# A change to a kernel

A Trainium2 kernel in Tile. Each change is traced through the code before it is run; then its result is given, and at the end why.

## The inputs

From the reference program:

~~~python
D_MODEL = 1024
BATCH = 1
SEQ = 512
DEPTH = 2
GRID_W = 64
CTX_LEN = 256
EPS = 1e-6
N_Q_HEADS = 8
N_KV_HEADS = 2
HEAD_DIM = 64
Q_PER_KV = N_Q_HEADS // N_KV_HEADS
ATTN_WIDTH = N_Q_HEADS * HEAD_DIM
KV_WIDTH = N_KV_HEADS * HEAD_DIM
Q_BLOCK = 128
ROPE_THETA = 10000.0
POOL_WINDOWS = (2, 4, 8, 16)
POOL_GROUP = 128
POOL_WIDTH = POOL_GROUP * len(POOL_WINDOWS)
SG_GROUPS = 4
SG_GROUP_WIDTH = 128
SG_CHUNK = 128
SG_WIDTH = SG_GROUPS * SG_GROUP_WIDTH
CONV_WIDTH = 512
CONV_K = 3
EVEN_IN = ATTN_WIDTH + 2 * KV_WIDTH + POOL_WIDTH
ODD_IN = 2 * SG_WIDTH + 3 * CONV_WIDTH
MIX_WIDTH = ATTN_WIDTH + POOL_WIDTH
N_GROUPS = 4
EXPERTS_PER_GROUP = 4
N_EXPERTS = N_GROUPS * EXPERTS_PER_GROUP
TOP_K = 2
D_EXPERT = 256
kernel_name = 'hybrid_diffusion_attn_pool_sgmlp_conv_hmoe'
~~~

The reference program's inputs, by name, type and shape:

~~~text
x: float32 [1, 512, 1024]
c: float32 [1, 1024]
ctx: float32 [1, 256, 1024]
c_ctx: float32 [1024]
mod_w: float32 [2, 1024, 6144]
mod_b: float32 [2, 6144]
norm1_g: float32 [2, 1024]
norm2_g: float32 [2, 1024]
even_w_in: float32 [1, 1024, 1280]
q_gain: float32 [1, 64]
k_gain: float32 [1, 64]
pool_w: float32 [1, 4, 128, 128]
pool_scale: float32 [1, 512]
even_w_out: float32 [1, 1024, 1024]
odd_w_in: float32 [1, 1024, 2560]
sg_gain: float32 [1, 4, 128]
sg_w: float32 [1, 4, 128, 128]
sg_b: float32 [1, 4, 128]
conv_w: float32 [1, 3, 1, 512]
odd_w_out: float32 [1, 1024, 1024]
router_g_w: float32 [2, 1024, 4]
router_g_b: float32 [2, 4]
router_e_w: float32 [2, 1024, 16]
router_e_b: float32 [2, 16]
w_gate: float32 [2, 16, 1024, 256]
w_up: float32 [2, 16, 1024, 256]
w_down: float32 [2, 16, 256, 1024]
~~~

## The kernel

This version passes the check below. Parts that the changes do not touch are left out, as marked.

~~~python
from contextlib import ExitStack
import numpy as np
import concourse.bass as bass
import concourse.bacc as bacc
import concourse.tile as tile
from concourse import mybir
from concourse.bass_utils import run_bass_kernel_spmd
F32 = mybir.dt.float32
F32R = mybir.dt.float32r
BF16 = mybir.dt.bfloat16
I32 = mybir.dt.int32
AF = mybir.ActivationFunctionType
ALU = mybir.AluOpType
AX = mybir.AxisListType
PSUM = bass.MemoryType.PSUM
ENG = mybir.EngineType
D = 1024
SEQ = 512
CTX = 256
NT = SEQ // 128
KT = D // 128
NH = 8
HD = 64
NKEY = CTX + SEQ
NKC = NKEY // 128
NE = 16
DE = 256
CAP = 128
# ... lines 29 to 35 stand in the diff
        out[name] = (o, n)
        o += n
    return out, o
C_COLS, C_N = _layout([("ident", 128), ("jsel", 4), ("jrow", 4), ("iota", 129), ("tri", 128), ("pcol", 1),
                       ("rc", 256), ("rs", 256), ("inv", 64), ("xid", NX), ("p2", 64)])
C_FIRST = 136
V_COLS, V_N = _layout([("c", 16), ("n1", 16), ("psc", 4), ("sgg", 4), ("cw", 12),
                       ("qg", 64), ("qgs", 64), ("kg", 64), ("kgs", 64), ("rb", 40),
                       ("bsh", 16), ("bsc", 16)])
def shape_constants():
    a = np.zeros((128, C_N), np.float32)
    def put(name, v):
        o, n = C_COLS[name]
# ... lines 49 to 55 stand in the diff
    pos = np.arange(SEQ)
    rows = (pos // 64).astype(np.float32)[:, None] * inv
    cols = (pos % 64).astype(np.float32)[:, None] * inv
    rc = np.concatenate([np.cos(rows), np.cos(rows), np.cos(cols), np.cos(cols)], 1).astype(np.float32)
    rs = np.concatenate([-np.sin(rows), np.sin(rows), -np.sin(cols), np.sin(cols)], 1).astype(np.float32)
    put("rc", rc.reshape(NT, 128, 64).transpose(1, 0, 2).reshape(128, 256))
# ... lines 62 to 64 left out
    for g, w in enumerate(WINS):
        lo = np.clip(t - w // 2, 0, SEQ)
# ... lines 67 to 72 left out
    js = np.zeros((128, 2, 2), np.float32)
# ... lines 74 to 84 left out
    def put(name, v):
        o, n = V_COLS[name]
        a[:, o:o + n] = v
# ... lines 88 to 102 left out
def lay_out(i):
# ... lines 104 to 124 left out
    out["woe"] = dense(f["even_w_out"][0], 0, D, 512, 4)
    out["wodd"] = dense(f["odd_w_in"][0], 0, 2560, 512, 4)
    out["woo"] = dense(f["odd_w_out"][0], 0, D, 512, 4)
    out["poolw"] = f["pool_w"][0].transpose(1, 0, 2).reshape(128, 512)
    out["sgw"] = f["sg_w"][0].transpose(2, 0, 1).reshape(128, 512)
    out["sgb"] = np.broadcast_to(f["sg_b"].reshape(1, 512), (128, 512))
# ... lines 131 to 138 stand in the diff
CUT, SQ, G2Q = (0, 640), (1,), 1
WE, WR, WS = (32, 20), (0, 0, 20), (12, 24)
RAW1, RAW2, RAW3 = 4, 6, 1
# ... lines 142 to 149 stand in the diff
FLY, FLY0 = 2, 15
AH, G2, G3 = 3, 2, 4
PL = SEQ + 16
class Builder:
    def __init__(self, tc, ins, out):
        self.tc, self.nc, self.i, self.out = tc, tc.nc, ins, out
# ... lines 156 to 161 left out
    def C(self, name, lo=0, hi=None):
        o, n = C_COLS[name]
        if o < C_FIRST:
            return self.cst0[:, o + lo:o + (n if hi is None else hi)]
        o -= C_FIRST
        return self.cst[:, o + lo:o + (n if hi is None else hi)]
    def V(self, name, lo=0, hi=None):
        o, n = V_COLS[name]
        return self.vec[:, o + lo:o + (n if hi is None else hi)]
    def pool(self, es, name, bufs=1, **kw):
        return es.enter_context(self.tc.tile_pool(name=name, bufs=bufs, reuse_waits="tile", **kw))
# ... lines 173 to 212 left out
    def raw(self, src, pool=None):
        t = (pool or self.rawp).tile([128, 2048], F32, name="raw")
        self.last_load = self.nc.sync.dma_start(t, src).ins
        return t
    def raw_any(self, src):
# ... lines 218 to 228 left out
        if len(self.flight) > FLY and self.nraw > FLY0:
            self.tc.add_manual_dep(self.last_load, self.flight[-1 - FLY].name,
                                   mybir.DependencyInfo(mybir.DependencyClass.Sync, mybir.DependencyReason.DATA),
                                   reason="few loads in flight")
        if GATE <= self.nraw <= RAW1 + RAW2 + RAW3 + 2:
            self.tc.add_manual_dep(self.last_load, self.gather[1].name,
# ... lines 235 to 237 left out
    def split(self, src):
        nc = self.nc
        hi = self.wsp.tile([128, 1024], F32R, name="wh")
        lo = self.wsp.tile([128, 1024], F32R, name="wl")
        self.last_hi = nc.scalar.copy(hi, src).ins
        nc.vector.tensor_tensor(lo, src, hi.bitcast(F32), op=ALU.subtract)
        return hi, lo
    def split_to(self, hi, lo, src):
        nc = self.nc
        nc.scalar.copy(hi, src)
        nc.vector.tensor_tensor(lo, src, hi.bitcast(F32), op=ALU.subtract)
# ... lines 249 to 264 left out
    def in_turn(self):
        prev = []
        def link(ins):
            if prev:
                self.tc.add_manual_dep(ins, prev[-1].name,
# ... lines 270 to 273 left out
    def in_turn_with(self, ins, before):
        self.tc.add_manual_dep(ins, before.name,
                               mybir.DependencyInfo(mybir.DependencyClass.NoSync, mybir.DependencyReason.DATA),
                               reason="in turn")
    def rsqrt(self, out, ss, n):
        for ins in self.rsqrt_steps(out, ss, n):
            pass
        return ins
    def setup(self):
# ... lines 283 to 291 left out
        self.ident = self.C("ident")
        self.ones_b = k.tile([128, 128], BF16, name="ones_b")
        nc.vector.memset(self.ones_b, 1.0)
        self.tri_b = k.tile([128, 128], BF16, name="tri_b")
        self.sc = k.tile([128, 16], F32, name="silu_c")
        nc.scalar.activation(self.sc, self.V("c"), AF.Silu)
        self.ada = self.adap.tile([128, 512], F32, name="ada")
        nc.vector.memset(self.ada, 0.0)
        self.rw = k.tile([128, 2, KT * 20], F32, name="rw")
        self.s1 = [k.tile([128, KT, 2], F32, name=f"s1_{l}") for l in range(2)]
# ... lines 302 to 310 stand in the diff
        self.bc = {}
    def table(self, func):
        t = self.sm.tile([128, 1], F32, name="tbl", bufs=1)
        self.nc.scalar.activation(t, self.ident[:, 0:1], func)
    def warm(self, n, after=None, sync=False, out=None):
        kind = mybir.DependencyClass.Sync if sync else mybir.DependencyClass.NoSync
        for _ in range(n):
            m = self.nc.tensor.matmul(self.ada if out is None else out, self.ones_b, self.ones_b[:, None, :].to_broadcast([128, 4, 128]),
                                      start=True, stop=True).ins
            if after is not None:
                self.tc.add_manual_dep(m, after.name, mybir.DependencyInfo(kind, mybir.DependencyReason.DATA),
                                       reason="clock")
                after = None
# ... lines 324 to 353 left out
    def ahead(self, loads, n=2):
# ... lines 355 to 396 left out
        ps = self.ada[:, 32:52]
        for kt in range(KT):
            nc.tensor.matmul(ps, col[:, kt // 4, kt % 4:kt % 4 + 1].to_broadcast([128, 128]), rw[:, kt // 4, kt % 4],
                             start=(kt == 0), stop=(kt == KT - 1))
        nc.vector.tensor_tensor(self.cb[l], ps, self.V("rb", 20 * l, 20 * l + 20), op=ALU.add)
# ... lines 402 to 405 left out
        def load(G, hf, kp):
            src = self.i["modw"][l, G, 2 * kp:2 * kp + 2, :, hf * 1024:(hf + 1) * 1024]
            return self.raw(src.rearrange("k p n -> p k n")).rearrange("p (k n) -> p k n", k=2)
# ... lines 409 to 411 left out
                nc.tensor.matmul(self.ada[r:r + 1], self.C("iota", 1, 2), acc[:, j * 512:(j + 1) * 512],
                                 start=True, stop=True, tile_position=(0, r))
# ... lines 414 to 425 left out
                acc = self.ad.tile([128, 1024], F32, name="acc", bufs=2)
# ... lines 427 to 437 left out
        for _ in range(LAG):
# ... lines 439 to 441 left out
    def back_end(self, l, G, n2=None):
# ... lines 443 to 450 left out
        nc.gpsimd.dma_start(self.rowd[l, G - 1], row.rearrange("(j r) n -> j r n", r=32)[:, 0])
        self.router_parts(l, row, 2 if G == 1 else 0)
    def bcasts(self, eng=None):
        for nm in ("g1", "s2", "sh2"):
# ... lines 455 to 461 stand in the diff
    def row_ss(self, s, pool, nm="junk", bufs=1):
        ss = self.sm.tile([128, 1], F32, name="ss", bufs=4)
        junk = pool.tile([128, D], BF16, name=nm, bufs=bufs)
        self.last_sq = self.nc.scalar.activation(junk, s, AF.Square, accum_out=ss).ins
        return ss
    def row_rstd(self, s, pool, nm="junk", bufs=1):
# ... lines 468 to 476 left out
        for _ in range(4):
# ... lines 478 to 487 left out
    def mod_T(self, xns, l, m, hi, lo, kt, ps, tmp, act=False, after=None):
# ... lines 489 to 502 left out
    def chunk(self, w, c, nk):
        per = nk // 2
        h, l = self.split(w[:, c * 1024:(c + 1) * 1024])
        h, l = (v.rearrange("p (k n) -> p k n", k=per) for v in (h, l))
        return [(c * per + k, h[:, k], l[:, k]) for k in range(per)]
# ... lines 508 to 510 left out
    def mm3(self, out, ah, al, bh, bl, start, stop):
        t = self.nc.tensor
        t.matmul(out, ah, bh, start=start, stop=False, skip_group_check=True)
        t.matmul(out, ah, bl, start=False, stop=False, skip_group_check=True)
        t.matmul(out, al, bh, start=False, stop=stop, skip_group_check=True)
    def dense_tok(self, raws, aT, pp, toks=range(NT)):
        outs = {t: pp.tile([128, 512], F32, name="acc", bufs=self.nacc) for t in toks}
# ... lines 518 to 527 left out
        outs = [pp.tile([128, 512], F32, name="acc", bufs=self.nacc) for _ in range(4)]
# ... lines 529 to 546 left out
    def even_mixer(self):
        nc, tc, i = self.nc, self.tc, self.i
        with ExitStack() as es:
# ... lines 550 to 555 left out
            with ExitStack() as e1:
# ... lines 557 to 562 left out
                qs = [pp.tile([128, 512], F32, name="acc", bufs=4) for _ in range(NT)]
                with ExitStack() as e2:
                    X = self.pool(e2, "ev_x")
                    cx = X.tile([128, 2, D], F32, name="cx")
                    wkv = X.tile([128, 2048], F32, name="wkv")
                    with ExitStack() as e3:
# ... lines 569 to 571 left out
                        wq = [self.raw(i["wq"][0, 0])]
                        m += [self.front_load(0, f) for f in range(1, 4)]
                        wq.append(self.raw(i["wq"][0, 1]))
                        nc.sync.dma_start(cx, i["ctx"].rearrange("(t p) d -> p t d", p=128))
                        self.late_loads()
                        xns = self.normed([self.h[:, t] for t in range(NT)], N)
                        with tc.issue_after(self.last_sq):
# ... lines 579 to 585 stand in the diff
                                self.mm3(out[t] if isinstance(out, list) else out[:, t], xh[:, kt, sl], xl[:, kt, sl], h, l,
                                         start(t), kt == KT - 1)
# ... lines 588 to 591 left out
                        def T(f):
                            for kt in (2 * f, 2 * f + 1):
                                self.mod_T(xns, 0, 0, xh, xl, kt, pp.tile([128, 512], F32, name="tr"), N,
                                           after=self.last_hi if kt == 0 else None)
# ... lines 596 to 622 left out
                    ps = [pp.tile([128, 512], F32, name="acc", bufs=4) for _ in range(4)]
# ... lines 624 to 671 left out
                            pt = self.rawp.tile([128, 2048], F32, name="raw")
# ... lines 673 to 759 left out
                sp = pp.tile([128, 1024], F32, name="sp", bufs=2)
# ... lines 761 to 766 left out
                st["last"] = nc.vector.tensor_reduce(mx, sp[:, :NKEY], axis=AX.X, op=ALU.max).ins
# ... lines 768 to 782 left out
                    tp = pp.tile([128, 512], F32, name="tp", bufs=2)[:, :384].rearrange("p (c n) -> p c n", c=3)
# ... lines 784 to 788 left out
            def values(h, tt):
                kv = h // 4
                ph, pl = st.pop(("p", h, tt))
                po = pp.tile([128, 512], F32, name="po")
                for c in range(NKC):
                    nc.tensor.matmul(po[:, :256], vst[:, c, kv], ph[:, c], start=(c == 0), stop=False)
                    nc.tensor.matmul(po[:, :256], vst[:, c, kv], pl[:, c], start=False, stop=(c == NKC - 1))
                os = S.tile([128, 256], F32, name="os")
                nc.scalar.copy(os, po[:, :256])
                ri = self.sm.tile([128, 2], F32, name="ri", bufs=4)
                nc.vector.reciprocal(ri, st.pop(("sm", h, tt)))
                ov = po[:, 256:256 + 2 * HD].rearrange("p (t d) -> p t d", t=2)
                for t2 in range(2):
                    nc.tensor.matmul(ov[:, t2], os[:, t2 * 128:(t2 + 1) * 128], self.C("p2"), start=True, stop=True)
                if h % 2 == 0:
                    st["otm"] = S.tile([128, 2, 2, HD], F32, name="otm")
                otm = st["otm"]
                nc.vector.tensor_tensor(otm[:, :, h % 2], ov, ri[:, :, None].to_broadcast([128, 2, HD]), op=ALU.mult)
                if h % 2:
                    p3 = pp.tile([128, 512], F32, name="po")[:, :256]
                    for t2 in range(2):
                        nc.tensor.transpose(p3[:, t2 * 128:(t2 + 1) * 128], otm[:, t2].rearrange("p a d -> p (a d)"), self.ident)
                    ts = slice(tt * 256, (tt + 1) * 256)
                    self.split_to(self.mixhead[:, 0, h // 2, ts], self.mixhead[:, 1, h // 2, ts], p3)
# ... lines 813 to 852 left out
        ps = pp.tile([128, 512], F32, name="po")
# ... lines 854 to 938 left out
        t = self.opp.tile([128, 1024], F32, name="sp", bufs=2)
        return [t[:, 0:512], t[:, 512:1024]]
    def op_load(self, wname, half):
        ws = {c: self.raw(self.i[wname][half, c]) for c in (1, 0)}
        return [lambda c=c, c2=c2: [(4 * c + k, h, lo) for k, h, lo in self.chunk(ws[c], c2, 4)] for c, c2 in self.ORDER]
    def op_proj(self, outs, ch, toks, kfirst, klast):
        for kt, h, lo in ch:
            m = (self.mixhead if kt < 4 else self.mixpool)[:, :, kt % 4]
            for t in toks:
                sl = slice(t * 128, (t + 1) * 128)
                self.mm3(outs[t], m[:, 0, sl], m[:, 1, sl], h, lo, kt == kfirst, kt == klast)
    def op_begin(self, wname):
        self.y0 = self.op_acc() + self.op_acc()
        self.opw = self.op_load(wname, 0)
        self.op_proj(self.y0, self.opw[0](), range(NT), 4, 3)
# ... lines 954 to 967 stand in the diff
            self.op_begin(wname)
        with ExitStack() as es:
            S = self.pool(es, f"op{l}")
# ... lines 971 to 975 left out
            def logits(src, half, dst):
                ps = pp.tile([128, 512], F32, name="tp", bufs=2).rearrange("p (k n) -> p k n", k=4)
# ... lines 978 to 981 left out
                def products():
                    for k4 in range(4):
                        kt = 4 * half + k4
                        m = nc.tensor.matmul(dst, tT[:, k4], rw[:, kt], start=False, stop=(kt == KT - 1),
                                             skip_group_check=True)
                    return m.ins
                return products
            def scaled(t, half):
                cs = slice(half * 512, (half + 1) * 512)
                if not half:
                    us[t] = S.tile([128, D], F32, name="u", bufs=3)
                return nc.vector.tensor_tensor(us[t][:, cs], self.h[:, t, cs], self.bc["s2"][:, cs], op=ALU.mult).ins
            def update(y, t, half):
                cs = slice(half * 512, (half + 1) * 512)
                z = S.tile([128, 512], F32, name="yo", bufs=2)
                nc.vector.tensor_tensor(z, y, self.bc["g1"][:, cs], op=ALU.mult)
                (nc.gpsimd if half == 0 else nc.vector).tensor_tensor(self.h[:, t, cs], self.h[:, t, cs], z, op=ALU.add)
                last = scaled(t, half) if half or t < 2 else None
                junk = S.tile([128, 512], BF16, name="junk")
                nc.scalar.activation(junk, self.h[:, t, cs], AF.Square, accum_out=ssq[:, half, t:t + 1])
                if half:
                    nc.scalar.dma_start(accv[t], self.h[:, t])
                return last
# ... lines 1005 to 1065 left out
            rb = {}
            for t in (2, 3):
                for ch in late:
                    proj(yb, ch, (t,), 2, 5)
                if t == 2:
                    last = update(yb[t], t, 1)
# ... lines 1072 to 1081 left out
            with tc.issue_after(last_rs):
                for t in (2, 3):
                    lgs(t, rb[t])
    def moe(self, l):
        nc = self.nc
        with ExitStack() as es:
# ... lines 1088 to 1101 stand in the diff
        nc = self.nc
        v = nc.vector
        T3 = lambda nm: R.tile([128, NT, 4], F32, name=nm)
        T2 = lambda nm: R.tile([128, NT], F32, name=nm)
        T4 = lambda nm, dt=F32: R.tile([128, NT, 4, 4], dt, name=nm)
# ... lines 1107 to 1113 stand in the diff
            n = 4 - d
            last = 5 * (n - 1) + 1
            v.tensor_tensor(bt[:, :, d:d + last:5], e[:, :, d:4], e[:, :, 0:n], op=ALU.is_gt)
            v.tensor_tensor(bt[:, :, 4 * d:4 * d + last:5], e[:, :, 0:n], e[:, :, d:4], op=ALU.is_ge)
        rk = R.tile([128, NT, 5, 4], F32, name="rk")
        v.tensor_reduce(rk.rearrange("p t g e -> p (t g) e"), bt.rearrange("p a (i j) -> p a i j", j=4), axis=AX.X, op=ALU.add)
# ... lines 1120 to 1125 left out
        A = f(Ab)
        pos = pp.tile([128, 512], F32, name="hp")[:, :(NT + 1) * NE].rearrange("p (t e) -> p t e", e=NE)
        for t in range(NT + 1):
            for s in range(t):
                m = nc.tensor.matmul(pos[:, t], self.ones_b, A[:, s], start=(s == 0), stop=(t == NT and s == NT - 1))
# ... lines 1131 to 1137 stand in the diff
        yield pa, rec, cnt
        g = self.lg[:, :, 0:4]
        ev = self.lg[:, :, 4:20].rearrange("p t (g e) -> p t g e", g=4)
        v.scalar_tensor_tensor(E1, re, 0.0, gb, op0=ALU.is_equal, op1=ALU.mult)
        v.scalar_tensor_tensor(E2, re, 1.0, gb, op0=ALU.is_equal, op1=ALU.mult)
        gmx, eg = T2("gmx"), T3("eg")
        v.tensor_reduce(gmx, g, axis=AX.X, op=ALU.max)
# ... lines 1145 to 1156 left out
        v.tensor_reduce(gs, eg, axis=AX.X, op=ALU.add)
        w1, w2, den, Wt, tmpw = T2("w1"), T2("w2"), T2("den"), T4("Wt"), T4("tmpw")
        v.scalar_tensor_tensor(den, ex, 1.0, gs, op0=ALU.add, op1=ALU.mult)
        v.reciprocal(w1, den)
        v.tensor_tensor(w2, w1, ex, op=ALU.mult)
        v.tensor_tensor(f(Wt), f(E1), bE(w1), op=ALU.mult)
# ... lines 1163 to 1173 stand in the diff
        cnt = tb["cnt"]
        nb = R.tile([128, NE], F32, name="nb")
        tmp = R.tile([128, NE], F32, name="nbt")
        v.tensor_scalar(nb, cnt, 128.0, None, op0=ALU.is_gt)
        for th in (256.0, 384.0):
            v.tensor_scalar(tmp, cnt, th, None, op0=ALU.is_gt)
            v.tensor_tensor(nb, nb, tmp, op=ALU.add)
        cs = R.tile([128, 2, 9 + NE], F32, name="cs")
# ... lines 1182 to 1194 left out
        v.tensor_tensor(off, xid, cb[:, None, 0:NE].to_broadcast([128, NX, NE]), op=ALU.subtract)
        v.tensor_scalar(off, off, -128.0, -128.0, op0=ALU.mult, op1=ALU.add)
        xe = R.tile([128, NX], F32, name="xe")
        v.tensor_tensor(selt, selx, self.C("iota", 0, NE)[:, None, :].to_broadcast([128, NX, NE]), op=ALU.mult)
        v.tensor_reduce(xe, selt, axis=AX.X, op=ALU.add)
# ... lines 1200 to 1217 stand in the diff
        with self.nc.allow_low_precision(reason="integers"):
# ... lines 1219 to 1228 stand in the diff
        rt = self.route(R, pp)
# ... lines 1230 to 1392 stand in the diff
        px = R.tile([128, NT, NE], F32, name="px")
        v.tensor_tensor(px, tb["pa"], tb["off"][:, x, None, :].to_broadcast([128, NT, NE]), op=ALU.add)
        v.tensor_tensor(px, px, tb["selx"][:, x, None, :].to_broadcast([128, NT, NE]), op=ALU.mult)
# ... lines 1396 to 1413 stand in the diff
            m, o = (256.0, l * NE * 256 + c * 128) if c < 2 else (128.0, l * NE * 128)
            v.scalar_tensor_tensor(wi[:, c:c + 1], tb["xe"][:, x:x + 1], m, pc, op0=ALU.mult, op1=ALU.add)
            v.tensor_scalar(wi[:, c:c + 1], wi[:, c:c + 1], float(o), None, op0=ALU.add)
        wii = R.tile([128, 3], I32, name="wii" + tag)
        v.tensor_copy(wii, wi)
        def load():
            ws = []
            for c in range(3):
                t = self.raw2.tile([128, 2048], F32, name="raw")
                src = self.i["wgu"] if c < 2 else self.i["wdn"]
                nc.gpsimd.indirect_dma_start(out=t, out_offset=None, in_=src,
                                             in_offset=bass.IndirectOffsetOnAxis(ap=wii[:, c:c + 1], axis=0),
# ... lines 1426 to 1432 stand in the diff
            tb["nx"][0:1, 0:1], engines=list(mybir.ALL_ENGINES), min_val=0, max_val=NX,
            skip_runtime_bounds_check_because="the number of further blocks")
# ... lines 1435 to 1447 stand in the diff
    arrays = lay_out(inputs)
    nc = bacc.Bacc("TRN2", target_bir_lowering=False, num_devices=1)
    ins = {n: nc.dram_tensor(n, arrays[n].shape, mybir.dt.from_np(arrays[n].dtype), kind="ExternalInput").ap()
           for n in NAMES}
    out = nc.dram_tensor("out", (SEQ, D), F32, kind="ExternalOutput").ap()
# ... lines 1453 to 1456 left out
~~~

## The check

Each version is built for the chip and then run in the instruction-level simulator with its race detector on. The run must end, and the outputs must be finite and agree with the reference within bounds. A version can fail by a data race, a semaphore race, a deadlock, NaN or inf, wrong values, a read of memory that it has not written, or a refusal by the build. The simulator fills memory that was never written with NaN and refuses most reads of bytes that still belong to an earlier tile. Tile gives a tile its slot at its first write; tiles of one tag take their slots in the order in which the code first writes them, while other ready work may be reordered; a deadlock over slots is found when the kernel is built.

## Change 1, to the kernel above

~~~diff
--- before.py
+++ after.py
@@ -29,7 +29,9 @@
 EPS = 1e-6
 WINS = (2, 4, 8, 16)
 NX = 7
-OOB = 4096.0
+HALF = D // 2
+ORD = [4 * (u % 4) + u // 4 for u in range(NE)]
+OOB = 8192.0
 def _layout(cols):
     out, o = {}, 0
     for name, n in cols:
@@ -49,7 +51,7 @@
         a[:, o:o + n] = v
     put("ident", np.eye(128))
     put("iota", np.arange(129)[None, :])
-    put("tri", np.triu(np.ones((128, 128)), 1))
+    put("tri", np.triu(np.ones((128, 128))))
     put("pcol", np.arange(128)[:, None])
     half = HD // 2
     inv = (np.float32(10000.0) ** (-np.arange(0, half, 2, dtype=np.float32) / np.float32(half))).astype(np.float32)
@@ -131,8 +133,8 @@
     rw = np.concatenate([f["router_g_w"], f["router_e_w"]], 2)
     out["rw"] = rw.reshape(2, KT, 128, 20).transpose(0, 2, 1, 3).reshape(2, 128, KT * 20)
     gu = np.stack([f["w_gate"], f["w_up"]], 3)
-    gu = gu.reshape(2, NE, 2, 4, 128, 2, DE).transpose(0, 1, 2, 4, 3, 5, 6)
-    out["wgu"] = gu.reshape(2 * NE * 2 * 128, 4 * 2 * DE)
+    gu = gu.reshape(2, NE, 2, 4, 128, 2, 2, DE // 2).transpose(0, 1, 2, 4, 3, 6, 5, 7)
+    out["wgu"] = np.ascontiguousarray(gu).reshape(2 * NE * 2 * 128, 4 * 2 * DE)
     wd = f["w_down"].reshape(2, NE, 2, 128, D).transpose(0, 1, 3, 2, 4)
     out["wdn"] = wd.reshape(2 * NE * 128, 2 * D)
     return {k: np.ascontiguousarray(v) for k, v in out.items()}
@@ -142,8 +144,7 @@
 STRAIGHT = (2, 0)
 CTX_ACT = True
 GATE = 13
-NAT = ((4, 0), (4, 0))
-YS, GB = 2, 3
+YS, GB = 3, 4
 AHD, LAG = 1, 1
 TK = (13, 14, 15, 17, 18, 19, 21, 22, 23, 25, 26, 27, 29, 30, 31, 33, 34, 36)
 FN, FD = 4, 7
@@ -302,9 +303,11 @@
         self.sh1 = [k.tile([128, KT, 2], F32, name=f"sh1_{l}") for l in range(2)]
         self.recI = k.tile([128, NT, 2], BF16, name="recI")
         for t in range(NT):
-            nc.gpsimd.memset(self.recI[:, t, 0:1], 128.0 * t - OOB)
-        self.oob = k.tile([128, 2], BF16, name="oob")
-        nc.gpsimd.memset(self.oob, OOB / 256)
+            nc.gpsimd.memset(self.recI[:, t, 0:1], 256.0 * t - OOB)
+        self.oob = k.tile([128, 5], BF16, name="oob")
+        nc.gpsimd.memset(self.oob, 0.0)
+        nc.gpsimd.memset(self.oob[0:1, 0:1], OOB)
+        nc.gpsimd.memset(self.oob[64:65, 0:1], 1.0)
         self.gather = {}
         self.cb = [k.tile([128, 20], F32, name=f"cb{l}") for l in range(2)]
         self.rowd = self.dr.tile([2, 2, 4, 512], F32, name="rowd")
@@ -455,7 +458,7 @@
             self.bcast(nm, self.bcp, eng)
     def bcast(self, nm, pool, eng=None):
         t = pool.tile([128, D], F32, name="bc_" + nm)
-        G, j = {"g1": (0, 0), "sh2": (0, 2), "s2": (1, 0), "g2": (1, 2)}[nm]
+        G, j = {"g1": (0, 0), "sh2": (0, 2), "s2": (1, 0)}[nm]
         src = self.rowd[self.l, G:G + 1, j:j + 2].rearrange("a j n -> a (j n)")
         (eng or self.nc.gpsimd).dma_start(t, src.to_broadcast([128, D]))
         self.bc[nm] = t
@@ -579,7 +582,7 @@
                             nc.scalar.dma_start(self.cst, i["cst"][:, C_FIRST:])
                             self.table(AF.Exp)
                         nc.gpsimd.tensor_copy(self.tri_b, self.C("tri"))
-                        nc.gpsimd.tensor_copy(self.recI[:, :, 1], self.C("pcol").to_broadcast([128, NT]))
+                        nc.gpsimd.tensor_scalar(self.recI[:, :, 1], self.C("pcol").to_broadcast([128, NT]), 2.0, None, op0=ALU.mult)
                         def mm(out, kt, h, l, start):
                             for t in range(NT):
                                 sl = slice(t * 128, (t + 1) * 128)
@@ -954,14 +957,16 @@
     def out_proj(self, wname, l):
         nc, tc = self.nc, self.tc
         R = self.R
-        self.td = self.dr.tile([SEQ, D], F32, name=f"td{l}")
-        self.acc = self.out if l == 1 else self.dr.tile([SEQ, D], F32, name="hd")
-        tdv = self.td.rearrange("(t p) d -> t p d", p=128)
-        accv = self.acc.rearrange("(t p) d -> t p d", p=128)
+        self.td = self.dr.tile([2 * SEQ, HALF], F32, name=f"td{l}")
+        self.acc = self.out.rearrange("s (h d) -> (s h) d", h=2) if l == 1 else self.dr.tile([2 * SEQ, HALF], F32, name="hd")
+        tdv = self.td.rearrange("(t p h) d -> t p (h d)", p=128, h=2)
+        accv = self.acc.rearrange("(t p h) d -> t p (h d)", p=128, h=2)
         self.lg = R.tile([128, NT, 20], F32, name="lg")
         self.bt = R.tile([128, NT * 5, 16], F32, name="bt")
         nc.gpsimd.memset(self.bt, 0.0)
-        self.bcast("g2", R, nc.scalar if G2Q else nc.gpsimd)
+        g2 = self.bc["g2"] = R.tile([128, HALF], F32, name="bc_g2")
+        for j in range(2):
+            (nc.scalar if G2Q else nc.gpsimd).dma_start(g2[64 * j:64 * j + 64], self.rowd[l, 1, 2 + j:3 + j].to_broadcast([64, HALF]))
         rw = self.rw[:, l].rearrange("p (k n) -> p k n", k=KT)
         if l:
             self.opp = self.pool(self.mx, "op_ps", space=PSUM)
@@ -1088,14 +1093,19 @@
             R = self.R = self.pool(es, f"mt{l}")
             self.raw3 = self.pool(es, f"raw3_{l}", bufs=RAW3) if RAW3 else None
             self.nraw = 0
-            self.gbuf = [R.tile([128, D], F32, name=f"gath{j}") for j in range(GB)]
+            self.gbuf = [R.tile([128, 2, HALF], F32, name=f"gath{j}") for j in range(GB)]
             for g in self.gbuf:
-                nc.scalar.activation(g, self.h[:, 0], AF.Copy, scale=0.0)
+                nc.scalar.activation(g.rearrange("p b d -> p (b d)"), self.h[:, 0], AF.Copy, scale=0.0)
+            self.ys = [R.tile([128, 2, HALF], F32, name=f"ys{j}") for j in range(YS)]
+            for y in self.ys:
+                nc.gpsimd.memset(y, 0.0)
+            self.added = {}
             self.experts(l, es)
             if l == 0:
-                accv = self.acc.rearrange("(t p) d -> t p d", p=128)
+                accv = self.acc.rearrange("(t p h) d -> t p (h d)", p=128, h=2)
                 for t in range(NT):
                     ld = nc.sync.dma_start(self.h[:, t], accv[t]).ins
+                    self.behind_adds(ld)
                     if not t:
                         self.h_load = ld
     def route(self, R, pp):
@@ -1107,7 +1117,8 @@
         f = lambda z: z.rearrange("p t g e -> p t (g e)")
         bE = lambda ap: ap[:, :, None].to_broadcast([128, NT, NE])
         tE = lambda z: z.rearrange("p t e -> p e t")
-        rec = R.tile([128, NE, NT, 3], BF16, name="rec")
+        rec = R.tile([128, NE, NT, 5], BF16, name="rec")
+        nc.gpsimd.tensor_copy(rec[:, :, :, 0:2], self.recI[:, None].to_broadcast([128, NE, NT, 2]))
         bt = self.bt
         e = self.lg.rearrange("p t (g e) -> p (t g) e", e=4)
         for d in range(1, 4):
@@ -1131,7 +1142,7 @@
             if t < NT:
                 nc.tensor.matmul(pos[:, t], self.tri_b, A[:, t], start=(t == 0), stop=True)
         pa = R.tile([128, NT, NE], F32, name="pa")
-        v.scalar_tensor_tensor(pa, pos[:, 0:NT], 1.0, A, op0=ALU.add, op1=ALU.mult)
+        v.tensor_tensor(pa, pos[:, 0:NT], A, op=ALU.mult)
         cnt = R.tile([128, NE], F32, name="cnt")
         v.tensor_copy(cnt, pos[:, NT])
         self.warm(WR[1], m.ins)
@@ -1163,11 +1174,11 @@
         v.tensor_tensor(f(tmpw), f(E2), bE(w2), op=ALU.mult)
         v.tensor_tensor(Wt, Wt, tmpw, op=ALU.add)
         wr, wq = R.tile([128, NE, NT], F32, name="wr"), R.tile([128, NE, NT], F32, name="wq")
-        v.tensor_copy(rec[:, :, :, 0], tE(f(Wt)))
-        v.tensor_tensor(wr, tE(f(Wt)), rec[:, :, :, 0], op=ALU.subtract)
-        v.tensor_copy(rec[:, :, :, 1], wr)
-        v.tensor_tensor(wq, wr, rec[:, :, :, 1], op=ALU.subtract)
-        v.tensor_copy(rec[:, :, :, 2], wq)
+        v.tensor_copy(rec[:, :, :, 2], tE(f(Wt)))
+        v.tensor_tensor(wr, tE(f(Wt)), rec[:, :, :, 2], op=ALU.subtract)
+        v.tensor_copy(rec[:, :, :, 3], wr)
+        v.tensor_tensor(wq, wr, rec[:, :, :, 3], op=ALU.subtract)
+        v.tensor_copy(rec[:, :, :, 4], wq)
         yield
     def route_extra(self, R, tb):
         nc, v = self.nc, self.nc.vector
@@ -1200,18 +1211,18 @@
         nx = R.tile([1, 1], I32, name="nx")
         v.tensor_copy(nx, cs[0:1, 0, 8 + NE:9 + NE])
         tb.update(selx=selx, off=off, xe=xe, nx=nx)
-    def onehot(self, pos, pool, eng):
-        oh = pool.tile([128, NT, 128], BF16, name="oh")
-        eng.tensor_tensor(oh, self.C("iota", 1, 129)[:, None, :].to_broadcast([128, NT, 128]),
-                          pos[:, :, None].to_broadcast([128, NT, 128]), op=ALU.is_equal)
-        return oh
-    def slots(self, oh, rec, ps):
+    def onehot(self, pos, b, pool):
+        oh = pool.tile([128, NT, 2, 64], BF16, name="oh", bufs=4)
+        io = self.C("iota", 1 + 64 * b, 65 + 64 * b)
+        self.nc.vector.tensor_tensor(oh, io[:, None, None, :].to_broadcast([128, NT, 2, 64]),
+                                     pos[:, :, None, None].to_broadcast([128, NT, 2, 64]), op=ALU.is_equal)
+        return oh.rearrange("p t h s -> p t (h s)")
+    def slots(self, oh, rec, ps, ids=True):
+        n = ps.shape[-1]
+        if ids:
+            self.nc.tensor.matmul(ps, self.tri_b, self.oob[:, :n], start=True, stop=False)
         for t in range(NT):
-            self.nc.tensor.matmul(ps, oh[:, t], rec[:, t], start=(t == 0), stop=(t == NT - 1))
-    def slot_ids(self, oh, ps):
-        self.nc.tensor.matmul(ps, self.ones_b, self.oob, start=True, stop=False)
-        for t in range(NT):
-            m = self.nc.tensor.matmul(ps, oh[:, t], self.recI[:, t], start=False, stop=(t == NT - 1))
+            m = self.nc.tensor.matmul(ps, oh[:, t], rec[:, t], start=(t == 0 and not ids), stop=(t == NT - 1))
         return m.ins
     def decode_idx(self, ps, n, R, tag):
         idx = R.tile([128, n], I32, name="idx" + tag)
@@ -1219,10 +1230,10 @@
             return idx, self.nc.vector.tensor_reduce(idx, ps[:, :, 0:2], axis=AX.X, op=ALU.add).ins
     def decode_w(self, ps, n, R, tag):
         w = R.tile([128, n], F32, name="w" + tag)
-        self.nc.vector.tensor_reduce(w, ps[:, :, 2:5], axis=AX.X, op=ALU.add)
+        self.nc.vector.tensor_reduce(w, ps, axis=AX.X, op=ALU.add)
         return w
     def experts(self, l, es):
-        nc = self.nc
+        nc, tc = self.nc, self.tc
         R = self.R
         S = self.pool(es, f"mo{l}", bufs=2)
         pp = self.pool(es, f"mop{l}", space=PSUM)
@@ -1230,163 +1241,197 @@
         pa, rec, cnt = next(rt)
         tb = dict(pa=pa, rec=rec, cnt=cnt)
         gui, dni = self.i["wgu"], self.i["wdn"]
-        ids, ws_, th, ws = {}, {}, {}, {}
+        ids, ws_, th, ws, gu, nrows = {}, {}, {}, {}, {}, {}
         def table(n):
-            return pp.tile([128, 512], F32, name="hp")[:, :n * 5].rearrange("p (e c) -> p e c", c=5)
+            return pp.tile([128, 512], F32, name="hp")[:, :n * 10].rearrange("p (e c) -> p e c", c=5)
         def group(a, b):
             sp = table(b - a)
-            for e in range(a, b):
-                oh = self.onehot(pa[:, :, e], S, nc.vector)
-                self.slot_ids(oh, sp[:, e - a, 0:2])
-                self.slots(oh, rec[:, e], sp[:, e - a, 2:5])
-            idx, _ = self.decode_idx(sp, b - a, R, str(a))
-            w = self.decode_w(sp, b - a, R, str(a))
-            for e in range(a, b):
-                ids[e], ws_[e] = idx[:, e - a:e - a + 1], w[:, e - a:e - a + 1]
+            for u in range(a, b):
+                for k in range(2):
+                    self.slots(self.onehot(pa[:, :, ORD[u]], k, S), rec[:, ORD[u]], sp[:, 2 * (u - a) + k])
+            n = 2 * (b - a)
+            idx, _ = self.decode_idx(sp, n, R, str(a))
+            w = self.decode_w(sp[:, :, 2:5], n, R, str(a))
+            for u in range(a, b):
+                for k in range(2):
+                    j = 2 * (u - a) + k
+                    ids[u, k], ws_[u, k] = idx[:, j:j + 1], w[:, j:j + 1]
         def first_group():
             sp = table(2)
-            ohs = []
-            for e in range(2):
-                ohs.append(self.onehot(pa[:, :, e], S, nc.vector))
-                m = self.slot_ids(ohs[e], sp[:, e, 0:2])
-                ids[e], last = self.decode_idx(sp[:, e:e + 1], 1, R, f"f{e}")
-                self.rows(e, ids[e])
-                if e:
-                    self.warm(WR[2], m)
-                    th.update({n: self.unit_a(n, S, pp) for n in range(2)})
-            with self.tc.issue_after(last):
+            ohs = {}
+            for k in range(2):
+                for u in range(2):
+                    j = 2 * u + k
+                    ohs[u, k] = oh = self.onehot(pa[:, :, ORD[u]], k, S)
+                    m = self.slots(oh, rec[:, ORD[u], :, 0:2], sp[:, j, 0:2])
+                    ids[u, k], last = self.decode_idx(sp[:, j:j + 1], 1, R, f"f{j}")
+                    self.rows(u, k, ids[u, k])
+                    if k == 0 and u:
+                        self.warm(WR[2], m)
+                        th.update({(n, 0): self.unit_t(n, 0, S, pp) for n in range(2)})
+            with tc.issue_after(last):
                 next(rt)
-            for e in range(2):
-                self.slots(ohs[e], rec[:, e], sp[:, e, 2:5])
-                ws_[e] = self.decode_w(sp[:, e:e + 1], 1, R, f"f{e}")
+            for u in range(2):
+                for k in range(2):
+                    j = 2 * u + k
+                    self.slots(ohs[u, k], rec[:, ORD[u], :, 2:5], sp[:, j, 2:5], False)
+            w = self.decode_w(sp[:, :, 2:5], 4, R, "f")
+            for u in range(2):
+                for k in range(2):
+                    ws_[u, k] = w[:, 2 * u + k:2 * u + k + 1]
             return last
-        def load(e):
-            if e >= NE:
-                return xload[e - NE]()
-            le = l * NE + e
+        def load(u):
+            if u >= NE:
+                return xload[u - NE]()
+            le = l * NE + ORD[u]
             ws = [self.raw_any(gui[(le * 2 + c) * 128:(le * 2 + c + 1) * 128]) for c in range(2)]
             ws.append(self.raw_any(dni[le * 128:(le + 1) * 128]))
             return ws
+        def counts():
+            c = R.tile([1, NE], I32, name="cnti")
+            nc.vector.tensor_copy(c.rearrange("p (a b) -> p a b", a=4), cnt[0:1].rearrange("p (b a) -> p a b", a=4))
+            regs = []
+            for u in range(0, NE, 4):
+                _, r = nc.values_load_multi_w_load_instructions(
+                    c[0:1, u:u + 4], engines=[ENG.PE, ENG.Activation, ENG.DVE], min_val=0, max_val=SEQ,
+                    skip_runtime_bounds_check_because="numbers of tokens")
+                regs += r
+            return regs
         nst = STRAIGHT[l]
         n = NE + nst
         xload = {}
         last = first_group()
         ahead = 2
         ws[0] = load(0)
-        with self.tc.issue_after(last):
-            gu = {0: self.gu_first(th[0], ws[0], S, pp)}
+        with tc.issue_after(last):
+            gu[0] = self.gu_new(pp)
+            self.gu_half(gu[0], th[0, 0], ws[0], 0)
+            self.gu_half(gu[0], th.pop((0, 0)), ws[0], 1)
         for u in range(n):
             if u + 1 < n:
                 ws[u + 1] = load(u + 1)
             if u == 0:
-                with self.tc.issue_after(last):
-                    self.gu_second(gu[u], th[u], ws[u])
+                with tc.issue_after(last):
+                    regs = counts()
                 group(2, 6)
-            else:
-                self.gu_second(gu[u], th[u], ws[u])
             if u == G2:
                 group(6, 10)
             if u == G3:
                 group(10, 16)
             if u == 5:
-                with self.tc.issue_after(last):
+                with tc.issue_after(last):
                     self.route_extra(R, tb)
             if u == 6:
                 for x in range(nst):
-                    (ids[NE + x], ws_[NE + x]), xload[x] = self.extra_tables(l, x, tb, S, pp, str(x))
+                    (ids[NE + x, 0], ids[NE + x, 1]), (ws_[NE + x, 0], ws_[NE + x, 1]), xload[x] = self.extra_tables(l, x, tb, S, pp, str(x))
             while ahead < min(n, u + AH + 1):
-                self.rows(ahead, ids[ahead])
+                for k in range(2):
+                    self.rows(ahead, k, ids[ahead, k])
                 ahead += 1
             if u + 2 < n:
-                th[u + 2] = self.unit_a(u + 2, S, pp)
+                th[u + 2, 0] = self.unit_t(u + 2, 0, S, pp)
             if u + 1 < n:
-                gu[u + 1] = self.gu_first(th[u + 1], ws[u + 1], S, pp)
-            self.down(gu.pop(u), ids[u], ws_[u], ws.pop(u), S, pp, self.gather[ahead - 1])
+                gu[u + 1] = self.gu_new(pp)
+                self.gu_half(gu[u + 1], th[u + 1, 0], ws[u + 1], 0)
+            hf = self.hidden(gu.pop(u), S, pp)
+            def rest():
+                if u + 1 < n:
+                    self.gu_half(gu[u + 1], th[u + 1, 0], ws[u + 1], 1)
+            def one():
+                self.down(hf, u, 0, ws_[u, 0], ws[u], pp)
+            def both():
+                t1 = self.unit_t(u, 1, S, pp)
+                one()
+                g1 = self.gu_new(pp)
+                self.gu_half(g1, t1, ws[u], 0)
+                self.gu_half(g1, t1, ws[u], 1)
+                rest()
+                h1 = self.hidden(g1, S, pp)
+                self.down(h1, u, 1, ws_[u, 1], ws[u], pp)
+            if u < NE:
+                with tc.If(regs[u] > 64) as cmp:
+                    both()
+                with cmp.Else():
+                    one()
+                    rest()
+            else:
+                both()
+            th.pop((u + 1, 0), None)
+            ws.pop(u)
+            for k in range(2):
+                self.add_rows(u, k, ids[u, k], self.gather[ahead - 1])
         if l == 0:
             self.pre = [self.raws("wodd", g) for g in (1, 2)]
         self.extras(l, tb, S, pp, nst)
-    def rows(self, n, idx):
-        self.gather[n] = self.nc.gpsimd.indirect_dma_start(out=self.gbuf[n % len(self.gbuf)], out_offset=None,
+    def rows(self, u, k, idx):
+        self.gather[u] = self.nc.gpsimd.indirect_dma_start(out=self.gbuf[u % len(self.gbuf)][:, k], out_offset=None,
                                                            in_=self.td,
                                                            in_offset=bass.IndirectOffsetOnAxis(ap=idx, axis=0),
-                                                           bounds_check=SEQ - 1, oob_is_err=False).ins
-    def unit_a(self, n, S, pp):
-        nc = self.nc
-        g = self.gbuf[n % len(self.gbuf)]
-        ks = KT - NAT[self.l][0]
-        th = S.tile([128, ks, 128], F32R, name="th")
-        tl = S.tile([128, ks, 128], F32R, name="tl")
-        tf = S.tile([128, NAT[self.l][0], 128], F32, name="tf")
-        for a in range(2):
-            tp = pp.tile([128, 4, 128], F32, name="tp", bufs=2)
-            for k4 in range(4):
-                kt = 4 * a + k4
-                nc.tensor.transpose(tp[:, k4], g[:, kt * 128:(kt + 1) * 128], self.ident)
-            n = min(max(ks - 4 * a, 0), 4)
-            if n:
-                self.split_to(th[:, 4 * a:4 * a + n], tl[:, 4 * a:4 * a + n], tp[:, :n])
-            if n < 4:
-                nc.scalar.copy(tf[:, 4 * a + n - ks:4 * a + 4 - ks], tp[:, n:])
-        return th, tl, tf
-    def gu_first(self, tht, ws, S, pp):
-        gu = pp.tile([128, 2, DE], F32, name="gu", bufs=2)
-        self.gu_half(gu, tht, ws, 0)
-        return gu
-    def gu_second(self, gu, tht, ws):
-        self.gu_half(gu, tht, ws, 1)
-    def gu_half(self, gu, tht, ws, c):
-        th, tl, tf = tht
-        ks = KT - NAT[self.l][0]
-        guf = gu.rearrange("p a b -> p (a b)")
-        for c2 in range(2):
-            kt = 4 * c + 2 * c2
-            if kt < ks:
-                for k4, h, lo in self.chunk(ws[c], c2, 4):
-                    kt = 4 * c + k4
-                    self.mm3(guf, th[:, kt], tl[:, kt], h, lo, kt == 0, kt == KT - 1)
-            else:
-                for a in range(2):
-                    self.nc.tensor.matmul(guf, tf[:, kt + a - ks], ws[c][:, (2 * c2 + a) * 512:(2 * c2 + a + 1) * 512],
-                                          start=False, stop=(kt + a == KT - 1), skip_group_check=True)
-    def down(self, gu, idx, w, ws, S, pp, after=None):
-        nc = self.nc
-        sg = S.tile([128, DE], F32, name="sg")
-        nc.scalar.activation(sg, gu[:, 0], AF.Silu)
-        hm = S.tile([128, DE], F32, name="hm")
-        nc.vector.tensor_tensor(hm, gu[:, 1], sg, op=ALU.mult)
-        hp = pp.tile([128, 512], F32, name="hp")[:, :256].rearrange("p (a b) -> p a b", a=2)
+                                                           bounds_check=2 * SEQ - 1, oob_is_err=False).ins
+    def unit_t(self, u, k, S, pp):
+        nc = self.nc
+        g = self.gbuf[u % len(self.gbuf)]
+        tp = pp.tile([128, 4, 128], F32, name="tp", bufs=2)
+        for c in range(4):
+            nc.tensor.transpose(tp[:, c], g[:, k, c * 128:(c + 1) * 128], self.ident)
+        tf = S.tile([128, 4, 128], F32, name="tf", bufs=3)
+        nc.scalar.copy(tf[:, 0:2], tp[:, 0:2])
+        nc.vector.tensor_copy(tf[:, 2:4], tp[:, 2:4])
+        return tf
+    def gu_new(self, pp):
+        return pp.tile([128, DE], F32, name="gu", bufs=2)
+    def gu_half(self, gu, tf, ws, c):
+        for k4 in range(4):
+            for j in range(2):
+                self.nc.tensor.matmul(gu[64 * j:64 * j + 64], tf[:, k4, 64 * c:64 * c + 64],
+                                      ws[c][:, k4 * 512 + j * 256:k4 * 512 + j * 256 + 256],
+                                      start=(c == k4 == 0), stop=(c == 1 and k4 == 3), tile_position=(0, 64 * j),
+                                      skip_group_check=True)
+    def hidden(self, gu, S, pp):
+        nc = self.nc
+        sg = S.tile([128, 128], F32, name="sg")
+        nc.scalar.activation(sg, gu[:, 0:128], AF.Silu)
+        hm = S.tile([128, 128], F32, name="hm")
+        nc.vector.tensor_tensor(hm, gu[:, 128:256], sg, op=ALU.mult)
+        hp = pp.tile([128, 512], F32, name="hp")[:, :128]
+        nc.tensor.transpose(hp, hm, self.ident)
+        hf = S.tile([128, 128], F32, name="hf")
+        nc.scalar.copy(hf, hp)
+        return hf
+    def down(self, hf, u, k, w, ws, pp):
+        nc = self.nc
+        yp = pp.tile([128, HALF], F32, name="yp", bufs=2)
         for j in range(2):
-            nc.tensor.transpose(hp[:, j], hm[:, j * 128:(j + 1) * 128], self.ident)
-        js = 2 - NAT[self.l][1]
-        if js:
-            hh = S.tile([128, js, 128], F32R, name="hh")
-            hl = S.tile([128, js, 128], F32R, name="hl")
-            self.split_to(hh, hl, hp[:, :js])
-        if NAT[self.l][1]:
-            hf = S.tile([128, NAT[self.l][1], 128], F32, name="hf")
-            nc.scalar.copy(hf, hp[:, js:])
-        ys = S.tile([128, D], F32, name="ys", bufs=YS)
-        yp = [pp.tile([128, 512], F32, name="yp", bufs=2) for _ in range(2)]
-        for j in range(2):
-            if j < js:
-                h, lo = self.split(ws[2][:, j * 1024:(j + 1) * 1024])
             for c in range(2):
-                cs = slice(c * 512, (c + 1) * 512)
-                if j < js:
-                    self.mm3(yp[c], hh[:, j], hl[:, j], h[:, cs], lo[:, cs], j == 0, j == 1)
+                nc.tensor.matmul(yp[64 * c:64 * c + 64], hf[:, 64 * j:64 * j + 64],
+                                 ws[2][:, j * 1024 + c * 512:j * 1024 + c * 512 + 512],
+                                 start=(j == 0), stop=(j == 1), tile_position=(0, 64 * c), skip_group_check=True)
+        nc.vector.scalar_tensor_tensor(self.ys[u % len(self.ys)][:, k], yp, w, self.bc["g2"], op0=ALU.mult, op1=ALU.mult)
+    def add_rows(self, u, k, idx, after=None):
+        tc = self.tc
+        s = self.nc.gpsimd.indirect_dma_start(out=self.acc, out_offset=bass.IndirectOffsetOnAxis(ap=idx, axis=0),
+                                              in_=self.ys[u % len(self.ys)][:, k], in_offset=None,
+                                              bounds_check=2 * SEQ - 1, oob_is_err=False, compute_op=ALU.add).ins
+        if after is not None:
+            tc.add_manual_dep(s, after.name, mybir.DependencyInfo(mybir.DependencyClass.NoSync, mybir.DependencyReason.DATA),
+                              reason="gathers first")
+        if u < NE:
+            g = u % 4
+            for (v, kk), o in self.added.items():
+                if v == u or v % 4 != g:
+                    tc.declare_no_dep(s, o.name, reason="other rows")
                 else:
-                    nc.tensor.matmul(yp[c], hf[:, j - js], ws[2][:, j * 1024 + c * 512:j * 1024 + c * 512 + 512],
-                                     start=(j == 0), stop=(j == 1), skip_group_check=True)
-        for c in range(2):
-            cs = slice(c * 512, (c + 1) * 512)
-            nc.vector.scalar_tensor_tensor(ys[:, cs], yp[c], w, self.bc["g2"][:, cs], op0=ALU.mult, op1=ALU.mult)
-        s = nc.gpsimd.indirect_dma_start(out=self.acc, out_offset=bass.IndirectOffsetOnAxis(ap=idx, axis=0),
-                                         in_=ys, in_offset=None, bounds_check=SEQ - 1, oob_is_err=False,
-                                         compute_op=ALU.add).ins
-        if after is not None:
-            self.tc.add_manual_dep(s, after.name,
-                                   mybir.DependencyInfo(mybir.DependencyClass.NoSync, mybir.DependencyReason.DATA),
-                                   reason="gathers first")
+                    self.wait_for(s, o)
+        else:
+            self.behind_adds(s)
+        self.added[u, k] = s
+    def wait_for(self, ins, before):
+        self.tc.add_manual_dep(ins, before.name,
+                               mybir.DependencyInfo(mybir.DependencyClass.Sync, mybir.DependencyReason.DATA),
+                               reason="the same rows")
+    def behind_adds(self, ins):
+        for o in self.added.values():
+            self.wait_for(ins, o)
     def extra_tables(self, l, x, tb, S, pp, tag):
         nc, v = self.nc, self.nc.vector
         R = self.R
@@ -1396,18 +1441,18 @@
         pos = R.tile([128, NT], F32, name="posx")
         v.tensor_reduce(pos, px, axis=AX.X, op=ALU.add)
         rx = R.tile([128, NT, 3, NE], F32, name="rx")
-        v.tensor_tensor(rx, tb["rec"].rearrange("p e t c -> p t c e"),
+        v.tensor_tensor(rx, tb["rec"][:, :, :, 2:5].rearrange("p e t c -> p t c e"),
                         tb["selx"][:, x, None, None, :].to_broadcast([128, NT, 3, NE]), op=ALU.mult)
         rr = R.tile([128, NT, 3], F32, name="rr")
         v.tensor_reduce(rr, rx, axis=AX.X, op=ALU.add)
-        rb = R.tile([128, NT, 3], BF16, name="rrb")
-        v.tensor_copy(rb, rr)
-        sp = pp.tile([128, 512], F32, name="hp")[:, :5].rearrange("p (e c) -> p e c", c=5)
-        oh = self.onehot(pos, S, v)
-        self.slot_ids(oh, sp[:, 0, 0:2])
-        self.slots(oh, rb, sp[:, 0, 2:5])
-        idx, _ = self.decode_idx(sp, 1, R, "x" + tag)
-        w = self.decode_w(sp, 1, R, "x" + tag)
+        rb = R.tile([128, NT, 5], BF16, name="rrb")
+        v.tensor_copy(rb[:, :, 2:5], rr)
+        v.tensor_copy(rb[:, :, 0:2], self.recI)
+        sp = pp.tile([128, 512], F32, name="hp")[:, :10].rearrange("p (e c) -> p e c", c=5)
+        for k in range(2):
+            self.slots(self.onehot(pos, k, S), rb, sp[:, k])
+        idx, _ = self.decode_idx(sp, 2, R, "x" + tag)
+        w = self.decode_w(sp[:, :, 2:5], 2, R, "x" + tag)
         wi = R.tile([128, 3], F32, name="wif")
         pc = self.C("pcol")
         for c in range(3):
@@ -1426,7 +1471,7 @@
                                              bounds_check=src.shape[0] - 1, oob_is_err=False)
                 ws.append(t)
             return ws
-        return (idx, w), load
+        return [idx[:, k:k + 1] for k in range(2)], [w[:, k:k + 1] for k in range(2)], load
     def extras(self, l, tb, S, pp, x0):
         nc, tc = self.nc, self.tc
         _, regs = nc.values_load_multi_w_load_instructions(
@@ -1435,13 +1480,16 @@
         with ExitStack() as es:
             for x in range(x0, NX):
                 es.enter_context(tc.If(regs[0] > x))
-                (idx, w), load = self.extra_tables(l, x, tb, S, pp, "d")
+                ids, w, load = self.extra_tables(l, x, tb, S, pp, "d")
                 ws = load()
-                self.rows(x, idx)
-                th = self.unit_a(x, S, pp)
-                gu = self.gu_first(th, ws, S, pp)
-                self.gu_second(gu, th, ws)
-                self.down(gu, idx, w, ws, S, pp)
+                for k in range(2):
+                    self.rows(x, k, ids[k])
+                    gu = self.gu_new(pp)
+                    tf = self.unit_t(x, k, S, pp)
+                    for c in range(2):
+                        self.gu_half(gu, tf, ws, c)
+                    self.down(self.hidden(gu, S, pp), x, k, w[k], ws, pp)
+                    self.add_rows(NE + x, k, ids[k])
 NAMES = ["x", "ctx", "cst", "vec", "modw", "modb", "n2", "wq", "wkv", "wp", "woe", "wodd", "woo",
          "poolw", "sgw", "sgb", "rw", "wgu", "wdn"]
 def kernel(**inputs):
~~~

### Trace

1. Hunks in order.
- Constants: `HALF`, `ORD`, `OOB=8192`; `tri` becomes inclusive; `wgu` is re-laid; `YS,GB=3,4`.
- `recI`/`oob`: new values, `oob` is [128,5]; `recI[:,:,1]` is doubled.
- `td`/`acc` become [1024,512] views; `g2` becomes [128,512] filled by two DMAs.
- `gbuf`, `ys`: four and three fixed tiles of [128,2,512]; `added` is new.
- `route`: `rec` has 5 columns; `pa` drops its +1.
- `onehot`, `slots`, `group`, `first_group`: 64 tokens per table, each twice.
- `experts`: `counts` registers and `tc.If`/`Else` per unit; tags tf, gu, hp, yp, hf.
- `add_rows`: `declare_no_dep`, plus manual Sync edges.
- Extras follow the same forms.

2. Ranks. With inclusive `tri`, `matmul(pos[:, t], self.tri_b, A[:, t])` gives row m the sum over k<=m, so `pa = pos*A` is rank+1 as before. `iota` columns 1..64 and 65..128 hold values 1..64 and 65..128, matching k=0 and k=1. `tri_b` is written by `nc.gpsimd.tensor_copy(self.tri_b, self.C("tri"))` before either use. Lines 1182 to 1194 are left out; whether they use `tri` is not visible.

3. Indices. `matmul(ps, self.tri_b, self.oob[:, :n])` sums `oob[0,0]=8192` into every row and `oob[64,0]=1` into rows 64..127. A hit adds 256t-8192+2p: row m<64 gives 2·token, row 64+s gives 2·token+1. For bf16, -7936, -7680 and -7424 are 31, 30 and 29 times 256, and 254 fits 8 bits, so all are exact. A miss gives 8192 or 8193, above 1023, and is skipped. Columns 2:5 of `oob` are zero, so weights get nothing extra.

4. Does a `start` in one table wipe another? The slots run one after another in one hp bank. By the Trainium skill's PSUM page, `first_mm` clears bits and not data, over bank and quadrants. Each five-matmul group ends before the next begins. In `first_group` the weight columns use `start=(t == 0 and not ids)` after the id groups are complete, so finished ids stay. Six units need 60 of 512 columns.

5. Layout. `wgu` axes become l,e,c,p,k4,j,(gate|up),128; `k4*512 + j*256` therefore selects gate_j then up_j. `tf[:, k4, 64c:64c+64]` holds feature 512c+128k4+p of the 64 tokens, because gather rows 64..127 are second halves. Output lands at partitions 64j. `hidden` transposes to columns 64j+s, and `down` contracts `hf` j with `ws[2]` j, putting output half c at 64c. `g2[64j:]` is loaded from `rowd[l,1,2+j]`. All three agree.

6. Column tiles: M=64 at (0,0) and (0,64), 128 rows, fp32 operands. `start=(c == k4 == 0)` is issued once for each j, over its own two quadrants. `gu` stays open across the branch, but owns its bank, so nothing else clears it. `yp` has the same form.

7. PSUM banks: hp 1, tp 2, gu 2, yp 2 and `ada` 1 make 8, the tags being those of the earlier code. SBUF: S falls from about 30 KiB to 13 KiB, while R gains 4 KiB for `gbuf` and 12 for `ys` and loses 2 for `g2`; the net is smaller.

8. Slots of tf (3): tf0, tf1, tf2 precede unit 0's `t1`, which takes tf0's slot; tf0 was fully read by the two `gu_half` calls. At trip u the live set is tf(u+1), tf(u+2), t1, exactly three. tf1 is finished by `rest()` in either branch before tf3 is written. For gu (2): `hidden(gu.pop(u))` frees one before `g1`, while gu(u+1) holds the other. `oh` has 4 slots and `first_group` holds exactly four. Is there a cycle? None appears. The last trip makes `rest()` empty.

9. Branches. They contain PE, ACT and DVE work only: transposes, copies, matmuls, Silu, the multiply. `counts` loads those three engines. `c` position u=4a+b receives `cnt` at 4b+a, equal to `ORD[u]`. For a count of 64 or less, k=1 has only skipped indices, so a `ys[:,1]` that the branch leaves alone adds nothing, and it was zeroed by `nc.gpsimd.memset(y, 0.0)`. For larger counts `both()` writes it. Builder handling of slots across an If is not shown.

10. Gathers. At trip u `rows(u+3)` refills `gbuf[(u-1)%4]`, whose readers, `unit_t(u-1,0)` and the branch's `unit_t(u-1,1)`, came earlier in code; Tile orders that. Ids arrive in time: u=2 needs ids 5 (from group 2..5), u=3 needs 6 (from G2=2), u=7 needs 10 (from G3=4), u=13 needs 16 (made at 6).

11. Do undeclared adds collide? The skill's DMA page warns that two accumulates on the same bytes lose additions. `ORD[u]` lies in expert group u%4. `Ab`, from which `A` and `pa` come, is masked by `gb`, so a token has one group; u and v with different remainders touch different tokens. Same u with k=0,1 covers different ranks. Same remainder takes `self.wait_for(s, o)`, a Sync edge. Straight extras and branch extras wait on all. `h` reloads call `behind_adds`.

12. Does dropping edges lose the wait on the initial `accv` writes? The Pool queue must wait for those stores before its first add; the later adds follow in that queue in code order, unless reordered. Lines that settle Tile's own history are not shown. `ys[u%3]` reuse is an ordinary tracked write after read.

13. Operands. `onehot` uses three free dimensions, as the existing `rx` product does. `scalar_tensor_tensor` reads one PSUM input, `yp`. GPSIMD touches no PSUM. `self.out.rearrange("s (h d) -> (s h) d")` merges strides 1024 and 512 cleanly, so row r starts at 512r. `wgu` extras still use 256 rows per expert.

14. No fault is established. The riskiest new access is the unordered accumulating scatter into `acc`; `if v == u or v % 4 != g` with the group mask closes it for disjoint rows. Residual doubt lies in the branch handling and the dropped edges. The forecast is a pass.

Verdict before the run: it passes the check (chance of passing: 70 in 100).

### Result

The version passed the check.

## Why change 1 passed

A near version deadlocked:

~~~text
DeadlockException: Deadlock detected!
Tile raw_3855 (needed by I-3856, InstDMACopy from kernel.py::216) is waiting for a slot of tag 'raw' (without tag= or offset=, a tile's tag is its name) of pool 'raw2_0' (bufs=6); all of that tag's slots are held by raw_3325, raw_3327, raw_3329, raw_3348, raw_3350, raw_3352.
Tile hp_3400 (needed by I-3403, InstMatmult from kernel.py::1223) is waiting for a slot of tag 'hp' (without tag= or offset=, a tile's tag is its name) of pool 'mop0' (bufs=1); all of that tag's slots are held by hp_3184.
[cut]
~~~

From that version to this one:

~~~diff
--- before.py
+++ after.py
@@ -1213,5 +1213,5 @@
         tb.update(selx=selx, off=off, xe=xe, nx=nx)
     def onehot(self, pos, b, pool):
-        oh = pool.tile([128, NT, 2, 64], BF16, name="oh", bufs=3)
+        oh = pool.tile([128, NT, 2, 64], BF16, name="oh", bufs=4)
         io = self.C("iota", 1 + 64 * b, 65 + 64 * b)
         self.nc.vector.tensor_tensor(oh, io[:, None, None, :].to_broadcast([128, NT, 2, 64]),
@@ -1263,5 +1263,5 @@
                 for u in range(2):
                     j = 2 * u + k
-                    ohs[u, k] = oh = self.onehot(pa[:, :, ORD[u]], k, R)
+                    ohs[u, k] = oh = self.onehot(pa[:, :, ORD[u]], k, S)
                     m = self.slots(oh, rec[:, ORD[u], :, 0:2], sp[:, j, 0:2])
                     ids[u, k], last = self.decode_idx(sp[:, j:j + 1], 1, R, f"f{j}")
~~~

The tightest place is `first_group`. It makes four one-hots, two units by two `k`, and every one is read again by the weight matmuls `self.slots(ohs[u, k], rec[:, ORD[u], :, 2:5], sp[:, j, 2:5], False)`. Those need columns 2:5 of `rec`, which `next(rt)` writes under `tc.issue_after(last)`, where `last` is the decode of the fourth table. So no one-hot can be released before the fourth exists, and all four need a slot at once. `bufs=4` gives exactly that.

The near version had `bufs=3`. Its `first_group` one-hots lay in `R`, so they had three slots of their own. The fourth waited for a weight matmul, which waited for `next(rt)`, which waited for the fourth's decode. This is a cycle.

The printed message does not name `oh`. It shows `hp_3400` blocked because `hp_3184` is held, likely the first group's table, still lacking its weights, with a later table behind it. The six held `raw` tiles are likely a consequence too. The cause is read from the code and from Tile's release rule, which the check above does not spell out: a slot is freed only after its tile's last access, read or write, which for these one-hots is the weight matmuls' read. Moving the tiles to `S` is not what cures it: three slots in `S` would still be one short, and four in `R` would be enough (both not run).

The trace in hindsight. The forecast was right. Step 8 decided it: "`oh` has 4 slots and `first_group` holds exactly four" is the count the near version missed by one. The step did not spell out why all four stay held, namely the weight matmuls behind `next(rt)`. 

Steps 9 and 12 rested on unprinted behaviour: slots across an `If`, and Tile's own history of the initial `accv` writes. Step 2 left open whether the omitted lines use `tri`. A deadlock over slots would have been found when the kernel is built; for the rest the pass shows no fault in the simulator only, for these inputs; it does not show a chip run.

To carry over. When a loop keeps every tile of a tag for a second pass, and that second pass waits on the loop's last result, count the tiles made in the loop against that tag's `bufs` in the pool it is drawn from.
